# A change to a kernel

A Trainium2 kernel in raw Bass. Each change is traced through the code before it is run; then its result is given, and at the end why.

## The inputs

From the reference program:

~~~python
D_MODEL = 1024
BATCH = 1
SEQ = 128
DEPTH = 2
DEC_BATCH = 1
DEC_SEQ = 512
PAST_LEN = 128
GRID_W = 64
EPS = 1e-6
ROPE_THETA = 10000.0
CHUNK = 128
Q_BLOCK = 128
ATT_HEAD_DIM = 64
ATT_WIDTH = D_MODEL // 2
ATT_HEADS = ATT_WIDTH // ATT_HEAD_DIM
ATT_KV_HEADS = ATT_HEADS // 4
ATT_KV_WIDTH = ATT_KV_HEADS * ATT_HEAD_DIM
SSD_WIDTH = D_MODEL // 2
SSD_HEAD_DIM = 64
SSD_HEADS = SSD_WIDTH // SSD_HEAD_DIM
SSD_GROUPS = 2
SSD_STATE = 64
SSD_CONV = 5
SSD_XBC = SSD_WIDTH + 2 * SSD_GROUPS * SSD_STATE
L0_IN = ATT_WIDTH + 2 * ATT_KV_WIDTH + SSD_WIDTH + SSD_XBC + 2 * SSD_HEADS
RET_HEADS = 4
RET_QK_WIDTH = D_MODEL
RET_V_WIDTH = 2 * D_MODEL
RET_DK = RET_QK_WIDTH // RET_HEADS
RET_DV = RET_V_WIDTH // RET_HEADS
L1_IN = 2 * RET_QK_WIDTH + 2 * RET_V_WIDTH
D_FF = -(-8 * D_MODEL // (3 * 256)) * 256
kernel_name = "hybrid_ssd_gqa_retention_diffusion_step"
F32 = jnp.float32
~~~

The reference program's inputs, by name, type and shape:

~~~text
x_prompt: float32 [1, 128, 1024]
x_sample: float32 [1, 512, 1024]
c: float32 [1, 1024]
cache_k0: float32 [1, 128, 2, 64]
cache_v0: float32 [1, 128, 2, 64]
state_ssd0: float32 [1, 2, 8, 64, 64]
state_ret1: float32 [1, 2, 4, 256, 512]
c_ctx: float32 [1024]
l0_w_ada: float32 [1024, 6144]
l0_b_ada: float32 [6144]
l0_norm_mix: float32 [1024]
l0_norm_ffn: float32 [1024]
l0_w_in: float32 [1024, 2064]
l0_w_out: float32 [1024, 1024]
l0_q_gain: float32 [64]
l0_k_gain: float32 [64]
l0_conv_w: float32 [5, 768]
l0_conv_b: float32 [768]
l0_dt_bias: float32 [2, 8]
l0_a_log: float32 [2, 8]
l0_d_skip: float32 [8]
l0_ssd_gain: float32 [512]
l0_w_gate: float32 [1024, 2816]
l0_w_up: float32 [1024, 2816]
l0_w_down: float32 [2816, 1024]
l1_w_ada: float32 [1024, 6144]
l1_b_ada: float32 [6144]
l1_norm_mix: float32 [1024]
l1_norm_ffn: float32 [1024]
l1_w_in: float32 [1024, 6144]
l1_w_out: float32 [2048, 1024]
l1_decay: float32 [2, 4]
l1_ret_gain: float32 [2048]
l1_w_gate: float32 [1024, 2816]
l1_w_up: float32 [1024, 2816]
l1_w_down: float32 [2816, 1024]
final_norm: float32 [1024]
~~~

## The kernel

This version passes the check below. Parts that the changes do not touch are left out, as marked.

~~~python
import concourse.bass as bass
from concourse import mybir
from contextlib import ExitStack, contextmanager
P = 128
D = 1024
KT = D // P
N_CTX = 128
N_LAT = 512
N = N_CTX + N_LAT
TT = N // P
GRID_W = 64
LT = N_LAT // P
HALF = N // 2
PAST = 128
EPS = 1e-6
HD = 64
NH = 8
NKV = 2
ATT_W = NH * HD
KV_W = NKV * HD
QKV_W = ATT_W + 2 * KV_W
SSD_W = NH * HD
ST = SSD_W // P
XBC_T = ST + 2
TAPS = 5
PADDED = N + 8
RH = 4
DK = 256
DV = 512
VT = DV // P
STRIP = N_LAT + (LT - 1) * P
D_FF = 2816
FT = D_FF // P
CHUNKS = [(0, 8), (8, 8), (16, 6)]
W = 256
SLOT = KT * W
OFF_Z = QKV_W
OFF_X = OFF_Z + SSD_W
OFF_DT = OFF_X + XBC_T * P
DTS = 2 * NH
ATT_SCALE = HD ** -0.5
K_SCALE = DK ** -0.5
ADA_JOBS = 6 * D // W
NM, NF, FIN, COND, CONV_B, SSD_G, CONV_W = (0, 16), (8, 24), 32, 40, 56, 62, 66
N_ROWS = 96
SH, SC, GA = (0, 24), (8, 32), (16, 40)
class Line:
    def __init__(self, eng, own):
        self.e, self.last = eng, own
        self.made, self.took, self.turn, self.per = {}, {}, None, {}
    def value(self, name, n):
        return n if self.turn is None else n + self.turn * self.per.get(name, 0)
    def up(self, name, k=1):
        self.last = name
        return self.told(name, k)
    def told(self, name, k=1):
        self.made[name] = self.made.get(name, 0) + k
        return k
    def ended(self):
        return self.value(self.last, self.made[self.last])
    def next(self, name, k=1):
        self.took[name] = self.took.get(name, 0) + k
        return self.value(name, self.took[name])
    def due(self, name, behind):
        self.next(name)
        assert self.turn is None or self.took[name] > behind, name
        return self.took[name] > behind
    def now(self, name, behind=0):
        return self.value(name, self.took[name] - behind)
    def skip(self, name, k=1):
        self.took[name] = self.took.get(name, 0) + k
    @contextmanager
    def loop(self, turns, per):
        made, took = dict(self.made), dict(self.took)
        with self.e.Fori(0, turns) as i:
            self.turn, self.per = i, per
            yield i
        self.turn = None
        for now, was in ((self.made, made), (self.took, took)):
            for name in now:
                grown = now[name] - was.get(name, 0)
                assert grown in (0, per.get(name, 0)), (name, grown, per)
                now[name] += grown * (turns - 1)
SIGNALS = {
# ... lines 85 to 106 left out
    "a_ready cum_made cum_read": "log decays; their running sums made, copied",
    "xt_made xt_read bt_made bt_read cb_made cb_read": "x, B token-major and C.B, made and copied",
    "rows_made arg_ready diag_exp rows_read": "a head's sums along the tokens; the diagonal's exponents, exponentials; sums used",
    "m_ready y_made y_read": "a head's decayed C.B; its y made, copied",
    "wst_arg wst_exp bw_ready fs_made s_out_ready": "the steps of the prompt's final states",
    "aT_made aT_read y32_ready l0_mixed": "attention's output turned, read; y normed; all split",
    "silu_ready gu32_ready gu_hi gu_ready ffn_over": "SiLU(gate), its product with up, that one's parts; the FFN's buffers free",
    "head_used decay_exp arg1_ready strip_exp": "a head's small inputs used; decay rates, the strip's exponents and exponentials",
    "grow_ready grow_used wcol_ready": "decays along the tokens made, used; those of the prompt's keys",
    "qk_in rope_done v_in kp_made kw_ready": "q and k off the banks, rotated; v; the prompt's k turned, decayed",
    "score_made sc_ready y_part qg_ready state_done": "scores made, decayed, used; q decayed, times the cached state",
    "state_made fs_ready fs_out0 fs_out1": "a final state made, copied, in DRAM",
    "yr_read g_in z32_ready yg_hi yg_ready": "y copied; SiLU(g); their product and its parts",
    "final_ready out_T y_by_act y_by_dve": "half of the features normed; a piece turned, copied by ScalarE, by VectorE",
    "out": "a result is in DRAM",
}
class Floor:
    def __init__(self, nc):
        self.nc, self.at, self.top = nc, (nc.sbuf_base + 31) // 32 * 32, nc.sbuf_usable_end
    def __call__(self, name, shape, dt=mybir.dt.float32):
        size = 4
        for n in shape[1:]:
            size *= n
        t = self.nc.alloc_sbuf_tensor_at(name, shape, dt, offset=self.at)
        self.at += (size + 31) // 32 * 32
        assert self.at <= self.top, (name, self.at, self.top)
        return t
def trunk_kernel(nc, I, O):
    f32, f32r = mybir.dt.float32, mybir.dt.float32r
    ALU, ACT = mybir.AluOpType, mybir.ActivationFunctionType
    X = mybir.AxisListType.X
    ctx = ExitStack()
    with ctx:
# ... lines 140 to 142 left out
        h_hi, h_lo = sb("h_hi", [P, KT, N], f32r), sb("h_lo", [P, KT, N], f32r)
        h_end = sb.at
        raw = [sb(f"raw{s}", [P, SLOT]) for s in range(2)]
        w_hi = [sb(f"w_hi{s}", [P, SLOT], f32r) for s in range(2)]
        w_lo = [sb(f"w_lo{s}", [P, SLOT], f32r) for s in range(2)]
# ... lines 148 to 195 left out
        G_LEN = LT * (N_LAT + P)
# ... lines 197 to 220 left out
        v_tok = sb("v_tok", [P, TT, DV])
# ... lines 222 to 232 left out
        yR = qk
        sb.at = phase_at
        y_out = sb("y_out", [P, TT, D])
        acc = ctx.enter_context(nc.psum_tensor("acc", [P, 4, 512], f32))
        mix = ctx.enter_context(nc.psum_tensor("mix", [P, 4, 512], f32))
        accf, mixf = (t[:, :, :].rearrange("p a b -> p (a b)") for t in (acc, mix))
        ADA = mix[:, 3, 256:256 + 192].rearrange("p (l j c) -> p l j c", l=2, c=2)
        rB = mixf[:, 512:512 + N]
        ROWS = mix[0:4, 3, 0:W]
        S = {name: ctx.enter_context(nc.semaphore(name)) for names in SIGNALS for name in names.split()}
        block = ctx.enter_context(nc.Block())
        SEGS = [(0, slice(0, N_CTX), slice(0, N_CTX), 0),
                (0, slice(N_CTX, HALF), slice(N_CTX, HALF), 1),
                (1, slice(0, HALF), slice(HALF, N), 1)]
        PARTS = [(slice(0, N_CTX), 0), (slice(N_CTX, N), 1)]
        tok = lambda t: slice(t * P, (t + 1) * P)
        pad = lambda t: slice(0, P) if t == 0 else slice(4 + t * P, 4 + (t + 1) * P)
        LAT = slice(4 + P, 4 + P + N_LAT)
        pair = lambda r: acc[:, 2 * r:2 * r + 2, 0:HALF]
        halves = lambda t: t.rearrange("p (b n) -> p b n", b=2)
        units = [(t, h) for t in range(TT) for h in range(NH)]
        COPIER = ["y_by_act" if n < TT or n % 2 else "y_by_dve" for n in range(2 * TT)]
        copied = lambda n: COPIER[:n + 1].count(COPIER[n])
        @block.sync
        def _(eng):
            sp = Line(eng, "sp")
            job, ada = [0], [0]
            def kpn(w):
                return w.rearrange("(k p) n -> p k n", p=P)
            def load(dst, src, name):
                k = dst.shape[1]
                for a, b in ((0, k // 2), (k // 2, k)):
                    eng.dma_start(dst[:, a:b, :], src[:, a:b, :]).then_inc(S[name], sp.up(name, 16))
            def slot():
                s = job[0] % 2
                job[0] += 1
                if sp.due(f"w_lo{s}", 1):
                    eng.wait_ge(S[f"w_lo{s}"], sp.now(f"w_lo{s}", 1))
                return s
            def panel(src, cols=W):
                s = slot()
                k = src.shape[1]
                load(raw[s][:, 0:k * cols].rearrange("p (k n) -> p k n", n=cols), src, f"raw_in{s}")
            def gate_up(gate, up, f):
                s = slot()
                v = raw[s][:, :].rearrange("p (k n) -> p k n", n=W)
                for a, w in ((0, gate), (P, up)):
                    ins = eng.dma_start(v[:, :, a:a + P], kpn(w)[:, :, bass.ds(f, P)])
                    ins.then_inc(S[f"raw_in{s}"], sp.up(f"raw_in{s}", 16))
            def first_panel(n):
                dst = first_slots[n][:, :].rearrange("p (k n) -> p k n", n=W)
                load(dst, kpn(I["l0_w_ada"])[:, :, n * W:(n + 1) * W], f"first_in{n}")
            def ada_panel(w, n):
                s = ada[0] % 2
                ada[0] += 1
                if sp.due("ada_used", 2):
                    eng.wait_ge(S["ada_used"], sp.now("ada_used", 2))
                load(ada_raw[s][:, :].rearrange("p (k n) -> p k n", n=W), kpn(w)[:, :, bass.ds(n, W)], f"ada_in{s}")
# ... lines 291 to 306 left out
            def aside(dst, src, slow=False):
                eng.dma_start(dst, src, allow_slow_non_contiguous=slow).then_inc(S["l0_in"], sp.up("l0_in", 16))
# ... lines 309 to 328 left out
            for n in range(8, ADA_JOBS):
                s = n % 2
                if n < 10:
                    eng.wait_ge(S[f"w_lo{s}"], 4)
                else:
                    eng.wait_ge(S["ada_used"], n - 1)
# ... lines 335 to 358 left out
                    for j in range(4):
                        panel(kpn(down)[:, f0:f0 + nf, j * W:j * W + W])
            ffn(0)
            w_in, w_out = kpn(I["l1_w_in"]), I["l1_w_out"]
            per = {"raw_in0": 128, "raw_in1": 128, "w_lo0": 4, "w_lo1": 4}
            with sp.loop(RH, per) as h:
                panel(w_in[:, :, bass.ds(h * DK, W)])
                panel(w_in[:, :, bass.ds(h * DK + D, W)])
                for j in range(2):
                    panel(w_in[:, :, bass.ds(h * DV + j * W + 2 * D, W)])
                for j in range(2):
                    panel(w_in[:, :, bass.ds(h * DV + j * W + 4 * D, W)])
                for j in range(2):
                    panel(w_out.rearrange("(h k p) n -> p (h k) n", p=P, k=VT)[:, bass.ds(h * VT, VT), j * 2 * W:(j + 1) * 2 * W], 2 * W)
            ffn(1)
            for n in range(2 * TT):
                half, t = divmod(n, TT)
                eng.wait_ge(S[COPIER[n]], copied(n))
                cols = slice(half * 512, (half + 1) * 512)
                dst = O[0][0, :, cols] if t == 0 else O[1][0, (t - 1) * P:t * P, cols]
                eng.dma_start(dst, y_out[:, t, cols]).then_inc(S["out"], sp.up("out", 16))
            eng.wait_ge(S[sp.last], sp.ended())
            for b in range(2):
                eng.wait_ge(S[f"fs_out{b}"], 32 * RH)
        @block.tensor
        def _(eng):
# ... lines 385 to 387 left out
            def next_tile():
                r = tile[0] % 2
                tile[0] += 1
                if pe.due(f"acc_free{r}", 1):
                    eng.wait_ge(S[f"acc_free{r}"], pe.now(f"acc_free{r}", 1))
                return r
            def next_job():
                s = job[0] % 2
                job[0] += 1
                eng.wait_ge(S[f"w_lo{s}"], pe.next(f"w_lo{s}"))
                return s
            def tile_a(s, xh, xl, kts, col, cols=W, came=None, h_from=None):
                r = next_tile()
                for k in range(kts):
                    if came:
                        eng.wait_ge(S[came], pe.next(came))
                    if h_from is not None:
                        eng.wait_ge(S["h_ready"], h_from + k + 1)
                    for n, (w, x) in enumerate(((w_hi[s], xh), (w_hi[s], xl), (w_lo[s], xh))):
                        for b in range(2):
                            last = mm(acc[:, 2 * r + b, 0:HALF], w[:, k * cols + col:k * cols + col + P],
                                      x[:, k, b * HALF:(b + 1) * HALF],
                                      start=(k == 0 and n == 0), stop=(k == kts - 1 and n == 2))
                last.then_inc(S[f"acc_ready{r}"], pe.up(f"acc_ready{r}"))
            def first_pair(s):
                r = [next_tile() for _ in range(2)]
                for k in range(KT):
                    eng.wait_ge(S["h_ready"], pe.next("h_ready"))
                    for c in range(2):
                        for n, (w, x) in enumerate(((w_hi[s], h_hi), (w_hi[s], h_lo), (w_lo[s], h_hi))):
                            for b in range(2):
                                last = mm(acc[:, 2 * r[c] + b, 0:HALF], w[:, k * W + c * P:k * W + (c + 1) * P],
                                          x[:, k, b * HALF:(b + 1) * HALF],
                                          start=(k == 0 and n == 0), stop=(k == KT - 1 and n == 2))
                        if k == KT - 1:
                            last.then_inc(S[f"acc_ready{r[c]}"], pe.up(f"acc_ready{r[c]}"))
            def tile_b(s, t, came=None):
                r = next_tile()
                for k in range(KT):
                    if came:
                        eng.wait_ge(S[came], pe.next(came))
                    for n, (x, w) in enumerate(((h_hi, w_hi[s]), (h_hi, w_lo[s]), (h_lo, w_hi[s]))):
                        last = mm(acc[:, 2 * r, 0:W], x[:, k, tok(t)], w[:, k * W:(k + 1) * W],
                                  start=(k == 0 and n == 0), stop=(k == KT - 1 and n == 2))
                last.then_inc(S[f"acc_ready{r}"], pe.up(f"acc_ready{r}"))
            def ada_turn(l, n, rows=2):
                eng.wait_ge(S["row_in"], pe.next("row_in"))
                for c in range(2):
                    last = mm(ADA[:, l, bass.ds(n * 2 + c, 1), :].rearrange("p o c -> p (o c)"),
                              ada_row[0:rows, c * P:(c + 1) * P], ident[0:2, 0:2] if rows == 2 else fold[:, :], start=True, stop=True)
                last.then_inc(S["ada_turned"], pe.up("ada_turned"))
# ... lines 439 to 455 left out
            def split_ada_job(l, n, turn_rows):
                ada_turn(l, n - 1, turn_rows)
                eng.wait_ge(S["ada_lo"], pe.next("ada_lo"))
                for k in range(KT):
                    cols = slice(k * W, (k + 1) * W)
                    mm(ROWS, sc4[:, k, :], ada_hi[:, cols], start=(k == 0), stop=False)
                    last = mm(ROWS[0:2, :], sc4[:, k, 0:2], ada_lo[:, cols], start=False, stop=(k == KT - 1))
                last.then_inc(S["ada_used"], pe.up("ada_used"))
            def rms_sum():
                eng.wait_ge(S["sq_done"], pe.next("sq_done"))
                for t in range(TT):
                    last = mm(mixf[:, t:t + 1], sq_sum[:, tok(t)], ones[:, 0:1], start=True, stop=True)
                last.then_inc(S["stat"], pe.up("stat"))
            def rms_back():
                eng.wait_ge(S["rinv"], pe.next("rinv"))
                for t in range(TT):
                    last = mm(mixf[:, 512 + t * P:512 + (t + 1) * P],
                              stt[:, 4, t:t + 1].broadcast_to([P, P]), ident[:, :], start=True, stop=True)
                last.then_inc(S["rb"], pe.up("rb"))
            def rms():
                rms_sum()
                rms_back()
# ... lines 478 to 537 left out
            U = len(units)
# ... lines 539 to 584 left out
            for t in range(TT):
# ... lines 586 to 589 left out
                last.then_inc(S["xt_made"], pe.up("xt_made"))
            eng.transpose(acc[:, 2, 0:P], conv[:, ST, pad(0)], ident[:, :]).then_inc(S["bt_made"], pe.up("bt_made"))
            for g in range(2):
                B, C = (conv[HD * g:HD * g + HD, ST + m, :] for m in range(2))
# ... lines 594 to 662 left out
                def gate_up(f, s_, first):
                    s = next_job()
                    if first:
                        first_pair(s)
                    else:
                        tile_a(s, h_hi, h_lo, KT, 0)
                        tile_a(s, h_hi, h_lo, KT, P)
                    if l == 0:
                        split_ada_job(1, f + s_ + 2, 2 if first else 4)
# ... lines 672 to 683 left out
                    for j in range(4):
                        s = next_job()
                        tile_a(s, gu_hi, gu_lo, nf, 0, came="gu_ready" if j == 0 else None)
                        tile_a(s, gu_hi, gu_lo, nf, P)
            ffn(0)
            ada_turn(1, ADA_JOBS - 1, 4)
            rms()
            pe.skip("h_ready", KT)
            h_made = pe.now("h_ready")
            per = {"w_lo0": 4, "w_lo1": 4, "acc_free0": 13, "acc_free1": 13, "acc_ready0": 13, "acc_ready1": 13,
                   "rope_done": 1, "kp_made": 1, "kw_ready": 1, "head_in": 16 * 8, "score_made": 5, "sc_ready": 5,
                   "y_part": 5, "qg_ready": 2, "state_done": 2, "v_in": 1, "state_made": 4, "fs_ready": 4, "yr_read": 1,
                   "sq_done": 1, "stat": 1, "rinv": 1, "rb": 1, "yg_ready": 4}
            with pe.loop(RH, per):
                for j in range(2):
                    s = next_job()
                    for c in range(2):
                        tile_a(s, h_hi, h_lo, KT, c * P, h_from=h_made - KT if j == c == 0 else None)
                for j in range(2):
                    s = next_job()
                    for t in range(TT):
                        tile_b(s, t)
                eng.wait_ge(S["acc_free0"], pe.now("acc_free0"))
                eng.wait_ge(S["acc_free1"], pe.now("acc_free1"))
                eng.wait_ge(S["rope_done"], pe.next("rope_done"))
                for k in range(2):
                    last = eng.transpose(mix[:, 0, k * P:(k + 1) * P], qk[:, 2 + k, 0:P], ident[:, :])
                last.then_inc(S["kp_made"], pe.up("kp_made"))
                def score(J):
                    n = N_LAT if J < LT else N_CTX
                    i0, j0 = (N_CTX, (J + 1) * P) if J < LT else (0, 0)
                    for k in range(2):
                        last = mm(mix[:, 1 + J % 2, 0:n], qk[:, 2 + k, j0:j0 + P], qk[:, k, i0:i0 + n],
                                  start=(k == 0), stop=(k == 1))
                    last.then_inc(S["score_made"], pe.up("score_made"))
                def states(b):
                    eng.wait_ge(S["qg_ready"], pe.next("qg_ready"))
                    for v in range(VT):
                        for k in range(2):
                            last = mm(acc[:, v, :], S0[:, b, k, v * P:(v + 1) * P], qg[:, k, :],
                                      start=(b == 0 and k == 0), stop=(b == 1 and k == 1))
                    last.then_inc(S["state_done"], pe.up("state_done"))
                score(0)
                score(1)
                eng.wait_ge(S["head_in"], pe.next("head_in", 16 * 8))
                states(0)
                eng.wait_ge(S["v_in"], pe.next("v_in"))
                for J in range(LT + 1):
                    eng.wait_ge(S["sc_ready"], pe.next("sc_ready"))
                    if J == LT:
                        eng.wait_ge(S["kw_ready"], pe.next("kw_ready"))
                    for v in range(VT):
                        if J < LT:
                            last = mm(acc[:, v, :], v_tok[:, J + 1, v * P:(v + 1) * P], sc_sb[:, J % 2, :], start=False, stop=False)
                        else:
                            last = mm(mix[:, 0, v * P:(v + 1) * P], v_tok[:, 0, v * P:(v + 1) * P], sc_p[:, :], start=True, stop=True)
# ... lines 740 to 742 left out
                def final_state(n):
                    b, k = divmod(n, 2)
                    if n >= 2:
                        eng.wait_ge(S["fs_ready"], pe.next("fs_ready"))
                    ins = mm(mix[:, 1 + n % 2, :], kw[:, b, k * P:(k + 1) * P], v_tok[:, 0, :], start=True, stop=True)
                    ins.then_inc(S["state_made"], pe.up("state_made"))
                final_state(0)
                final_state(1)
# ... lines 751 to 757 left out
                tile_a(s, h_hi, h_lo, KT, P)
                eng.wait_ge(S["fs_ready"], pe.next("fs_ready", 2))
                rms_back()
                s = next_job()
# ... lines 762 to 779 left out
        def _(eng):
            ac = Line(eng, "act")
            act = eng.activation
            job, tile = [0], [0]
            def split_hi():
                s = job[0] % 2
                job[0] += 1
                eng.wait_ge(S[f"raw_in{s}"], ac.next(f"raw_in{s}", 32))
                act(w_hi[s][:, :], raw[s][:, :], ACT.Copy).then_inc(S[f"w_hi{s}"], ac.up(f"w_hi{s}"))
            def ada_rows(rows=2):
                eng.wait_ge(S["ada_used"], ac.next("ada_used"))
                act(ada_row[0:rows, :], ROWS[0:rows, :], ACT.Copy).then_inc(S["row_in"], ac.up("row_in"))
            def split_ada_hi(s):
                eng.wait_ge(S[f"ada_in{s}"], ac.next(f"ada_in{s}", 32))
                eng.wait_ge(S["ada_used"], ac.now("ada_used"))
                act(ada_hi[:, :], ada_raw[s][:, :], ACT.Copy).then_inc(S["ada_hi"], ac.up("ada_hi"))
            def tile_of():
                r = tile[0] % 2
                tile[0] += 1
                eng.wait_ge(S[f"acc_ready{r}"], ac.next(f"acc_ready{r}"))
                return r
            def pass_tiles(n):
                for _ in range(n - 1):
                    ac.skip(f"acc_ready{tile[0] % 2}")
                    tile[0] += 1
                tile_of()
            def root(n=TT):
                eng.wait_ge(S["mean"], ac.next("mean"))
                act(stt[:, 1, 0:n], stt[:, 0, 0:n], ACT.Sqrt).then_inc(S["root"], ac.up("root"))
            def modulate(l, m):
                for k in range(KT):
                    eng.wait_ge(S["normed"], ac.next("normed"))
                    for cols, c in PARTS:
                        ins = act(h_hi[:, k, cols], nbuf[k % 4][:, cols], ACT.Identity, bias=mod[l][:, SH[m] + k, c:c + 1])
                    ins.then_inc(S["h_hi"], ac.up("h_hi"))
            def small(dst, src):
                eng.dma_start(dst, src).then_inc(S["setup_in"], ac.up("setup_in", 16))
# ... lines 817 to 830 left out
            eng.wait_ge(S[ac.last], ac.ended())
            act(sc4[:, :, 0:2], scond[:, :, :], ACT.Copy).then_inc(S["sc_hi"], ac.up("sc_hi"))
            for n in range(6):
                ada_rows()
# ... lines 835 to 841 left out
            for j in range(8):
                if j == 3:
                    eng.wait_ge(S["l0_in"], ac.next("l0_in", 16 * 13))
                    act(dtw_hi[:, :, :], dtw[:, :, :], ACT.Copy).then_inc(S["dtw_hi"], ac.up("dtw_hi"))
                if j < 3:
                    for t in range(TT):
# ... lines 848 to 881 left out
                if j == 5:
                    r = tile_of()
                    act(halves(dtT), acc[0:DTS, 2 * r:2 * r + 2, 0:HALF], ACT.Copy).then_inc(S["act"], ac.up("act"))
                    eng.wait_ge(S[ac.last], ac.ended())
                    eng.sem_inc(S[f"acc_free{r}"], ac.told(f"acc_free{r}"))
# ... lines 887 to 903 left out
            eng.wait_ge(S["kT_made"], ac.next("kT_made"))
            act(kT[:, :], accf[:, 0:N + PAST], ACT.Copy).then_inc(S["act"], ac.up("act"))
            for t in range(TT):
                eng.wait_ge(S["qT_made"], ac.next("qT_made"))
# ... lines 908 to 939 left out
            for t in range(TT):
                eng.wait_ge(S["aT_made"], ac.next("aT_made"))
                ins = act(h_hi[:, 0:ST, tok(t)], acc[:, 2 + t % 2, :].rearrange("p (j n) -> p j n", j=4), ACT.Copy)
                ins.then_inc(S["h_hi"], ac.up("h_hi"))
            split_hi()
            pass_tiles(4)
            split_hi()
            root()
            for j in range(ST):
                eng.wait_ge(S["y32_ready"], ac.next("y32_ready"))
                act(h_hi[:, ST + j, :], y_buf[j % 2], ACT.Copy).then_inc(S["h_hi"], ac.up("h_hi"))
            pass_tiles(4)
            split_hi()
# ... lines 953 to 984 left out
                        pass_tiles(2)
                        if not (l == 1 and f0 == CHUNKS[-1][0] and j >= 2):
                            split_hi()
            for s in range(2):
                ac.skip(f"ada_in{s}", 32)
            ffn(0)
            root()
            eng.wait_ge(S["gain_ready"], ac.next("gain_ready"))
            modulate(1, 0)
            per = {"acc_ready0": 13, "acc_ready1": 13, "acc_free0": 9, "acc_free1": 9, "raw_in0": 128, "raw_in1": 128,
                   "w_hi0": 4, "w_hi1": 4, "qk_in": 1, "v_in": 1, "head_in": 128, "decay_exp": 1, "arg1_ready": 1, "strip_exp": 1,
                   "grow_used": 2, "grow_ready": 2, "wcol_ready": 1, "mean": 1, "root": 1, "z32_ready": 4, "yg_hi": 4, "yg_ready": 4,
                   "g_in": 4, "state_made": 4, "fs_ready": 4, "fs_out0": 32, "fs_out1": 32, "act": 18}
            with ac.loop(RH, per):
                for j in range(2):
                    for c in range(2):
                        r = tile_of()
                        ins = act(halves(qk[:, 2 * j + c, :]), pair(r), ACT.Copy, scale=1.0 if j == 0 else K_SCALE)
                        ins.then_inc(S["act"], ac.up("act"))
                        eng.wait_ge(S[ac.last], ac.ended())
                        eng.sem_inc(S[f"acc_free{r}"], ac.told(f"acc_free{r}"))
                    split_hi()
                    if j == 0:
                        eng.wait_ge(S["head_in"], ac.next("head_in", 128))
                        act(acol[:, :], acol[:, :], ACT.Exp).then_inc(S["decay_exp"], ac.up("decay_exp"))
                eng.wait_ge(S[ac.last], ac.ended())
                eng.sem_inc(S["qk_in"], ac.told("qk_in"))
                eng.wait_ge(S["arg1_ready"], ac.next("arg1_ready"))
                act(strip[:, :], strip[:, :], ACT.Exp).then_inc(S["strip_exp"], ac.up("strip_exp"))
                act(grow[:, :], ramp[:, 0, :], ACT.Exp, scale=acol[:, 0:1]).then_inc(S["grow_ready"], ac.up("grow_ready"))
                for b in range(2):
                    ins = act(wcol[:, b:b + 1], pcol[:, b:b + 1], ACT.Exp, scale=acol[:, b:b + 1])
                ins.then_inc(S["wcol_ready"], ac.up("wcol_ready"))
                for j in range(2):
                    for t in range(TT):
                        r = tile_of()
                        act(v_tok[:, t, j * W:(j + 1) * W], acc[:, 2 * r, 0:W], ACT.Copy).then_inc(S["act"], ac.up("act"))
                        eng.wait_ge(S[ac.last], ac.ended())
                        eng.sem_inc(S[f"acc_free{r}"], ac.told(f"acc_free{r}"))
                    split_hi()
                eng.wait_ge(S[ac.last], ac.ended())
                eng.sem_inc(S["v_in"], ac.told("v_in"))
                eng.wait_ge(S["grow_used"], ac.next("grow_used"))
                act(grow[:, :], ramp[:, 1, :], ACT.Exp, scale=acol[:, 1:2]).then_inc(S["grow_ready"], ac.up("grow_ready"))
                eng.wait_ge(S["grow_used"], ac.next("grow_used"))
                for n in range(4):
                    eng.wait_ge(S["state_made"], ac.next("state_made"))
                    if n >= 2:
                        eng.wait_ge(S[f"fs_out{n % 2}"], ac.next(f"fs_out{n % 2}", 16))
                    act(tbuf[:, n % 2, 0:DV], mix[:, 1 + n % 2, :], ACT.Copy).then_inc(S["fs_ready"], ac.up("fs_ready"))
                def y_high(v):
                    eng.wait_ge(S["z32_ready"], ac.next("z32_ready"))
                    act(yg_hi[:, v, :], h32[:, :], ACT.Copy).then_inc(S["yg_hi"], ac.up("yg_hi"))
                for v in range(VT):
                    r = tile_of()
# ... lines 1040 to 1046 left out
                    eng.sem_inc(S["g_in"], ac.told("g_in"))
# ... lines 1048 to 1069 left out
        def _(eng):
            v = Line(eng, "dve")
            tt, ts, st3 = eng.tensor_tensor, eng.tensor_scalar, eng.scalar_tensor_tensor
            job, tile = [0], [0]
            def split_lo():
                s = job[0] % 2
                job[0] += 1
                eng.wait_ge(S[f"w_hi{s}"], v.next(f"w_hi{s}"))
                ins = tt(w_lo[s][:, :], raw[s][:, :], w_hi[s][:, :].bitcast(f32), ALU.subtract)
                ins.then_inc(S[f"w_lo{s}"], v.up(f"w_lo{s}"))
            def pass_tiles(n):
                for _ in range(n):
                    v.skip(f"acc_ready{tile[0] % 2}")
                    tile[0] += 1
            def tile_of():
                r = tile[0] % 2
                tile[0] += 1
                eng.wait_ge(S[f"acc_ready{r}"], v.next(f"acc_ready{r}"))
                return r
            def square_in(src, first):
                if first:
                    tt(sq_sum[:, :], src, src, ALU.mult).then_inc(S["dve"], v.up("dve"))
                    eng.wait_ge(S[v.last], v.ended())
                else:
                    tt(sq[:, :], src, src, ALU.mult).then_inc(S["dve"], v.up("dve"))
                    eng.wait_ge(S[v.last], v.ended())
                    tt(sq_sum[:, :], sq_sum[:, :], sq[:, :], ALU.add).then_inc(S["dve"], v.up("dve"))
                    eng.wait_ge(S[v.last], v.ended())
            def inverse_root(n, name="dve"):
                m, r, y, t, out = (stt[:, i, 0:n] for i in range(5))
                eng.wait_ge(S["root"], v.next("root"))
                eng.reciprocal(y, r).then_inc(S["dve"], v.up("dve"))
                eng.wait_ge(S[v.last], v.ended())
                tt(t, y, y, ALU.mult).then_inc(S["dve"], v.up("dve"))
                eng.wait_ge(S[v.last], v.ended())
                tt(t, t, m, ALU.mult).then_inc(S["dve"], v.up("dve"))
                eng.wait_ge(S[v.last], v.ended())
                ts(t, t, -0.5, 1.5, ALU.mult, ALU.add).then_inc(S["dve"], v.up("dve"))
                eng.wait_ge(S[v.last], v.ended())
                tt(out, y, t, ALU.mult).then_inc(S[name], v.up(name))
            def rms_to_inverse(width, before=None):
                eng.wait_ge(S[v.last], v.ended())
                eng.sem_inc(S["sq_done"], v.told("sq_done"))
                if before:
                    before()
                eng.wait_ge(S["stat"], v.next("stat"))
                ts(stt[:, 0, 0:TT], mixf[:, 0:TT], 1.0 / width, EPS, ALU.mult, ALU.add).then_inc(S["mean"], v.up("mean"))
                inverse_root(TT, "rinv")
            def rms(width, meanwhile=None):
                rms_to_inverse(width)
                if meanwhile:
                    meanwhile()
                eng.wait_ge(S["rb"], v.next("rb"))
            def modulate(l, m):
                def normed(k):
                    for cols, c in PARTS:
                        ins = st3(nbuf[k % 4][:, cols], xT[:, k, cols], gain[l][m][:, k, c:c + 1], rB[:, cols], ALU.mult, ALU.mult)
                    ins.then_inc(S["normed"], v.up("normed"))
                normed(0)
                for k in range(KT):
                    if k + 1 < KT:
                        if k >= 3:
                            eng.wait_ge(S["h_ready"], v.made["h_ready"] - 2)
                        normed(k + 1)
                    eng.wait_ge(S["normed"], v.made["normed"] - (k + 1 < KT))
                    eng.wait_ge(S["h_hi"], v.next("h_hi"))
                    for cols, c in PARTS:
                        ins = st3(h_lo[:, k, cols], nbuf[k % 4][:, cols], mod[l][:, SH[m] + k, c:c + 1],
                                  h_hi[:, k, cols].bitcast(f32), ALU.add, ALU.subtract)
                    ins.then_inc(S["h_ready"], v.up("h_ready"))
                eng.wait_ge(S[v.last], v.ended())
            def mods(l, a, b):
                tt(mod[l][:, a:b, :], ADA[:, l, a:b, :],
                         b_ada[:, l, a:b].unsqueeze(2).broadcast_to([P, b - a, 2]), ALU.add).then_inc(S["mod_read"], v.up("mod_read"))
                eng.wait_ge(S[v.last], v.ended())
            def gains(l, m):
                row = (NM, NF)[m][l]
                for c in range(2):
                    ins = st3(gain[l][m][:, :, c], mod[l][:, SC[m]:SC[m] + KT, c], 1.0, vec[:, row:row + KT], ALU.add, ALU.mult)
                return ins
            def into_x(l, m, d, squares=True):
                r = tile_of()
                for b, src, dst, c in SEGS:
                    ins = st3(xT[:, d, dst], acc[:, 2 * r + b, src], mod[l][:, GA[m] + d, c:c + 1], xT[:, d, dst], ALU.mult, ALU.add)
                ins.then_inc(S["dve"], v.up("dve"))
                eng.wait_ge(S[v.last], v.ended())
                eng.sem_inc(S[f"acc_free{r}"], v.told(f"acc_free{r}"))
                eng.wait_ge(S[v.last], v.ended())
                if squares:
                    square_in(xT[:, d, :], d == 0)
# ... lines 1160 to 1272 left out
            U = len(units)
# ... lines 1274 to 1323 left out
            def y_in(h):
                eng.wait_ge(S["y_made"], v.next("y_made"))
                dst = yT[HD * (h % 2):HD * (h % 2) + HD, h // 2, :]
                eng.tensor_copy(dst[:, 0:N_CTX], mix[0:HD, 2, (h % 2) * P:(h % 2 + 1) * P])
                ins = eng.tensor_copy(dst[:, N_CTX:], mix[0:HD, h % 2, :])
                ins.then_inc(S["y_read"], v.up("y_read"))
            for h in range(NH):
# ... lines 1331 to 1367 left out
                eng.wait_ge(S["rows_read"], v.next("rows_read"))
                eng.wait_ge(S["dve"], v.made["dve"])
                for J in range(LT):
                    if J < LT - 1:
# ... lines 1372 to 1396 left out
            for t in range(TT):
                eng.wait_ge(S["aT_made"], v.next("aT_made"))
                eng.wait_ge(S["h_hi"], v.next("h_hi"))
                ins = tt(h_lo[:, 0:ST, tok(t)], acc[:, 2 + t % 2, :].rearrange("p (j n) -> p j n", j=4), h_hi[:, 0:ST, tok(t)].bitcast(f32), ALU.subtract)
                ins.then_inc(S["aT_read"], v.up("aT_read"))
# ... lines 1402 to 1420 left out
            def y_normed(j):
                ins = st3(y_buf[j % 2], zT[:, j, :], vec[:, SSD_G + j:SSD_G + j + 1], rB, ALU.mult, ALU.mult)
                ins.then_inc(S["y32_ready"], v.up("y32_ready"))
            y_normed(0)
            for j in range(ST):
                if j + 1 < ST:
                    y_normed(j + 1)
                eng.wait_ge(S["h_hi"], v.next("h_hi"))
                ins = tt(h_lo[:, ST + j, :], y_buf[j % 2], h_hi[:, ST + j, :].bitcast(f32), ALU.subtract)
                ins.then_inc(S["h_ready"], v.up("h_ready"))
# ... lines 1431 to 1474 left out
            def layer1_modulation():
                eng.wait_ge(S["ada_turned"], v.next("ada_turned", 24))
                mods(1, 0, 48)
                gains(1, 0)
                gains(1, 1).then_inc(S["gain_ready"], v.up("gain_ready"))
                eng.wait_ge(S[v.last], v.ended())
            rms(D, layer1_modulation)
            modulate(1, 0)
            eng.wait_ge(S["l1_in"], v.next("l1_in", 16 * 5))
            eng.wait_ge(S[v.last], v.ended())
            eng.sem_inc(S["head_used"], v.told("head_used"))
            per = {"acc_ready0": 13, "acc_ready1": 13, "acc_free0": 4, "acc_free1": 4, "w_hi0": 4, "w_hi1": 4, "w_lo0": 4, "w_lo1": 4,
                   "head_in": 128, "decay_exp": 1, "arg1_ready": 1, "strip_exp": 1, "grow_ready": 2, "grow_used": 2, "wcol_ready": 1,
                   "qk_in": 1, "rope_done": 1, "kp_made": 1, "kw_ready": 1, "score_made": 5, "sc_ready": 5, "y_part": 5,
                   "qg_ready": 2, "state_done": 2, "yr_read": 1,
                   "sq_done": 1, "stat": 1, "mean": 1, "root": 1, "rinv": 1, "rb": 1,
                   "g_in": 4, "z32_ready": 4, "yg_hi": 4, "yg_ready": 4, "head_used": 1}
            per["dve"] = 45
            flat = lambda a: a.rearrange("p a n -> p (a n)")
            with v.loop(RH, per):
                split_lo()
# ... lines 1496 to 1509 left out
                split_lo()
                eng.wait_ge(S["qk_in"], v.next("qk_in"))
                for m in range(2):
                    a, b = qk[:, 2 * m, N_CTX:], qk[:, 2 * m + 1, N_CTX:]
# ... lines 1514 to 1518 left out
                    tt(a, r[0], r[1], ALU.subtract)
                    tt(b, r[2], r[3], ALU.add).then_inc(S["rope_done" if m else "dve"], v.up("rope_done" if m else "dve"))
                    eng.wait_ge(S[v.last], v.ended())
                eng.wait_ge(S["strip_exp"], v.next("strip_exp"))
                ins = tt(strip[:, (LT - 1) * P:LT * P], strip[:, (LT - 1) * P:LT * P], ident[:, :], ALU.add)
                ins.then_inc(S["dve"], v.up("dve"))
                eng.wait_ge(S[v.last], v.ended())
                def decayed(b):
                    eng.wait_ge(S["grow_ready"], v.next("grow_ready"))
                    ins = tt(qg[:, :, :], qk[:, 0:2, N_CTX:], grow[:, :].unsqueeze(1).broadcast_to([P, 2, N_LAT]), ALU.mult)
                    ins.then_inc(S["qg_ready"], v.up("qg_ready"))
                    eng.wait_ge(S[v.last], v.ended())
                    eng.sem_inc(S["grow_used"], v.told("grow_used"))
                decayed(0)
                for j in range(2):
                    pass_tiles(TT)
                    split_lo()
                eng.wait_ge(S["kp_made"], v.next("kp_made"))
                eng.wait_ge(S["wcol_ready"], v.next("wcol_ready"))
                for b in range(2):
                    ins = ts(kw[:, b, :], mix[:, 0, 0:DK], wcol[:, b:b + 1], None, ALU.mult)
                ins.then_inc(S["kw_ready"], v.up("kw_ready"))
                for J in range(LT + 1):
                    eng.wait_ge(S["score_made"], v.next("score_made"))
                    if J == 0:
                        eng.wait_ge(S[v.last], v.ended())
# ... lines 1545 to 1556 left out
                eng.tensor_copy(yR[:, :, 0:N_CTX], mix[:, 0, :].rearrange("p (a n) -> p a n", a=VT))
                eng.tensor_copy(yR[:, :, N_CTX:], acc[:, :, :]).then_inc(S["yr_read"], v.up("yr_read"))
                eng.wait_ge(S[v.last], v.ended())
                for j in range(VT):
# ... lines 1561 to 1566 left out
                for n in range(VT):
                    eng.wait_ge(S["g_in"], v.next("g_in"))
                    tt(h32[:, :], tbuf[:, n % 2, :], yR[:, n, :], ALU.mult).then_inc(S["z32_ready"], v.up("z32_ready"))
                    eng.wait_ge(S[v.last], v.ended())
# ... lines 1571 to 1595 left out
        def _(eng):
# ... lines 1597 to 1606 left out
            with po.loop(RH, per) as h:
# ... lines 1608 to 1620 left out
                for n in range(4):
                    b, k = divmod(n, 2)
                    eng.wait_ge(S["fs_ready"], po.next("fs_ready"))
                    eng.sem_inc(S["pool_go"], 1)
                    ins = eng.dma_start(one(O[5][0, b, o, k * P:(k + 1) * P, :]), tbuf[:, n % 2, 0:DV])
# ... lines 1626 to 1628 left out
_INS = ["x_prompt", "x_sample", "c", "cache_k0", "cache_v0", "state_ssd0", "state_ret1", "c_ctx",
# ... lines 1630 to 1633 left out
_OUTS = [(1, N_CTX, D), (1, N_LAT, D), (1, N_CTX, NKV, HD), (1, N_CTX, NKV, HD),
# ... lines 1635 to 1641 left out
    def rope(dim):
        f = dim // 4
        inv = np.float32(10000.0) ** (-np.arange(f, dtype=np.float32) / np.float32(f))
        ang = np.concatenate([row[:, None] * inv, col[:, None] * inv], axis=1).astype(np.float32)
        return np.stack([np.cos(ang.astype(np.float64)), np.sin(ang.astype(np.float64))])
# ... lines 1647 to 1654 left out
def kernel(**inputs):
# ... lines 1656 to 1660 left out
    arrays, ins, outs = {}, {}, []
    given = {name: _np.ascontiguousarray(inputs[name]) for name in _INS}
    for name, a in {**given, **_constants()}.items():
        arrays[f"in_{name}_dram"] = a
        ins[name] = nc.dram_tensor(f"in_{name}_dram", a.shape, _mybir.dt.from_np(a.dtype), kind="ExternalInput").ap()
    for i, shape in enumerate(_OUTS):
        outs.append(nc.dram_tensor(f"out_{i}_dram", shape, _mybir.dt.float32, kind="ExternalOutput").ap())
# ... lines 1668 to 1671 left out
~~~

## The check

Each version is built for the chip and then run in the instruction-level simulator with its race detector on. The run must end, and the outputs must be finite and agree with the reference within bounds. A version can fail by a data race, a semaphore race, a deadlock, NaN or inf, wrong values, a read of memory that it has not written, or a refusal by the build. The simulator fills memory that was never written with NaN and refuses most reads of bytes that still belong to an earlier tile.

## Change 1, to the kernel above

~~~diff
--- before.py
+++ after.py
@@ -113,7 +113,7 @@
     "silu_ready gu32_ready gu_hi gu_ready ffn_over": "SiLU(gate), its product with up, that one's parts; the FFN's buffers free",
     "head_used decay_exp arg1_ready strip_exp": "a head's small inputs used; decay rates, the strip's exponents and exponentials",
     "grow_ready grow_used wcol_ready": "decays along the tokens made, used; those of the prompt's keys",
-    "qk_in rope_done v_in kp_made kw_ready": "q and k off the banks, rotated; v; the prompt's k turned, decayed",
+    "qk_in rope_done v_half v_made v_in kp_made kw_ready": "q and k off the banks, rotated; v made over half of the features; a tile of v made; v off the banks; the prompt's k turned, decayed",
     "score_made sc_ready y_part qg_ready state_done": "scores made, decayed, used; q decayed, times the cached state",
     "state_made fs_ready fs_out0 fs_out1": "a final state made, copied, in DRAM",
     "yr_read g_in z32_ready yg_hi yg_ready": "y copied; SiLU(g); their product and its parts",
@@ -239,6 +239,7 @@
         ADA = mix[:, 3, 256:256 + 192].rearrange("p (l j c) -> p l j c", l=2, c=2)
         rB = mixf[:, 512:512 + N]
         ROWS = mix[0:4, 3, 0:W]
+        V_BANKS = [acc[:, t, :] for t in range(4)] + [mix[:, 3, :]]
         S = {name: ctx.enter_context(nc.semaphore(name)) for names in SIGNALS for name in names.split()}
         block = ctx.enter_context(nc.Block())
         SEGS = [(0, slice(0, N_CTX), slice(0, N_CTX), 0),
@@ -365,7 +366,7 @@
                 panel(w_in[:, :, bass.ds(h * DK, W)])
                 panel(w_in[:, :, bass.ds(h * DK + D, W)])
                 for j in range(2):
-                    panel(w_in[:, :, bass.ds(h * DV + j * W + 2 * D, W)])
+                    panel(w_in[:, j * KT // 2:(j + 1) * KT // 2, bass.ds(h * DV + 2 * D, DV)], DV)
                 for j in range(2):
                     panel(w_in[:, :, bass.ds(h * DV + j * W + 4 * D, W)])
                 for j in range(2):
@@ -690,7 +691,7 @@
             rms()
             pe.skip("h_ready", KT)
             h_made = pe.now("h_ready")
-            per = {"w_lo0": 4, "w_lo1": 4, "acc_free0": 13, "acc_free1": 13, "acc_ready0": 13, "acc_ready1": 13,
+            per = {"w_lo0": 4, "w_lo1": 4, "acc_free0": 8, "acc_free1": 8, "acc_ready0": 8, "acc_ready1": 8, "v_half": 1, "v_made": TT,
                    "rope_done": 1, "kp_made": 1, "kw_ready": 1, "head_in": 16 * 8, "score_made": 5, "sc_ready": 5,
                    "y_part": 5, "qg_ready": 2, "state_done": 2, "v_in": 1, "state_made": 4, "fs_ready": 4, "yr_read": 1,
                    "sq_done": 1, "stat": 1, "rinv": 1, "rb": 1, "yg_ready": 4}
@@ -699,12 +700,20 @@
                     s = next_job()
                     for c in range(2):
                         tile_a(s, h_hi, h_lo, KT, c * P, h_from=h_made - KT if j == c == 0 else None)
+                for r in range(2):
+                    eng.wait_ge(S[f"acc_free{r}"], pe.now(f"acc_free{r}"))
                 for j in range(2):
                     s = next_job()
                     for t in range(TT):
-                        tile_b(s, t)
-                eng.wait_ge(S["acc_free0"], pe.now("acc_free0"))
-                eng.wait_ge(S["acc_free1"], pe.now("acc_free1"))
+                        for k in range(KT // 2):
+                            x, cols = j * KT // 2 + k, slice(k * DV, (k + 1) * DV)
+                            for n, (a, w) in enumerate(((h_hi, w_hi[s]), (h_hi, w_lo[s]), (h_lo, w_hi[s]))):
+                                last = mm(V_BANKS[t], a[:, x, tok(t)], w[:, cols],
+                                          start=(x == 0 and n == 0), stop=(x == KT - 1 and n == 2))
+                        if j == 1:
+                            last.then_inc(S["v_made"], pe.up("v_made"))
+                    if j == 0:
+                        last.then_inc(S["v_half"], pe.up("v_half"))
                 eng.wait_ge(S["rope_done"], pe.next("rope_done"))
                 for k in range(2):
                     last = eng.transpose(mix[:, 0, k * P:(k + 1) * P], qk[:, 2 + k, 0:P], ident[:, :])
@@ -991,10 +1000,10 @@
             root()
             eng.wait_ge(S["gain_ready"], ac.next("gain_ready"))
             modulate(1, 0)
-            per = {"acc_ready0": 13, "acc_ready1": 13, "acc_free0": 9, "acc_free1": 9, "raw_in0": 128, "raw_in1": 128,
+            per = {"acc_ready0": 8, "acc_ready1": 8, "acc_free0": 4, "acc_free1": 4, "v_half": 1, "v_made": TT, "raw_in0": 128, "raw_in1": 128,
                    "w_hi0": 4, "w_hi1": 4, "qk_in": 1, "v_in": 1, "head_in": 128, "decay_exp": 1, "arg1_ready": 1, "strip_exp": 1,
                    "grow_used": 2, "grow_ready": 2, "wcol_ready": 1, "mean": 1, "root": 1, "z32_ready": 4, "yg_hi": 4, "yg_ready": 4,
-                   "g_in": 4, "state_made": 4, "fs_ready": 4, "fs_out0": 32, "fs_out1": 32, "act": 18}
+                   "g_in": 4, "state_made": 4, "fs_ready": 4, "fs_out0": 32, "fs_out1": 32, "act": 8}
             with ac.loop(RH, per):
                 for j in range(2):
                     for c in range(2):
@@ -1015,15 +1024,13 @@
                 for b in range(2):
                     ins = act(wcol[:, b:b + 1], pcol[:, b:b + 1], ACT.Exp, scale=acol[:, b:b + 1])
                 ins.then_inc(S["wcol_ready"], ac.up("wcol_ready"))
-                for j in range(2):
-                    for t in range(TT):
-                        r = tile_of()
-                        act(v_tok[:, t, j * W:(j + 1) * W], acc[:, 2 * r, 0:W], ACT.Copy).then_inc(S["act"], ac.up("act"))
-                        eng.wait_ge(S[ac.last], ac.ended())
-                        eng.sem_inc(S[f"acc_free{r}"], ac.told(f"acc_free{r}"))
-                    split_hi()
-                eng.wait_ge(S[ac.last], ac.ended())
-                eng.sem_inc(S["v_in"], ac.told("v_in"))
+                eng.wait_ge(S["v_half"], ac.next("v_half"))
+                split_hi()
+                for t in range(TT):
+                    eng.wait_ge(S["v_made"], ac.next("v_made"))
+                    ins = act(v_tok[:, t, :], V_BANKS[t], ACT.Copy)
+                ins.then_inc(S["v_in"], ac.up("v_in"))
+                split_hi()
                 eng.wait_ge(S["grow_used"], ac.next("grow_used"))
                 act(grow[:, :], ramp[:, 1, :], ACT.Exp, scale=acol[:, 1:2]).then_inc(S["grow_ready"], ac.up("grow_ready"))
                 eng.wait_ge(S["grow_used"], ac.next("grow_used"))
@@ -1483,7 +1490,7 @@
             eng.wait_ge(S["l1_in"], v.next("l1_in", 16 * 5))
             eng.wait_ge(S[v.last], v.ended())
             eng.sem_inc(S["head_used"], v.told("head_used"))
-            per = {"acc_ready0": 13, "acc_ready1": 13, "acc_free0": 4, "acc_free1": 4, "w_hi0": 4, "w_hi1": 4, "w_lo0": 4, "w_lo1": 4,
+            per = {"acc_ready0": 8, "acc_ready1": 8, "acc_free0": 4, "acc_free1": 4, "w_hi0": 4, "w_hi1": 4, "w_lo0": 4, "w_lo1": 4,
                    "head_in": 128, "decay_exp": 1, "arg1_ready": 1, "strip_exp": 1, "grow_ready": 2, "grow_used": 2, "wcol_ready": 1,
                    "qk_in": 1, "rope_done": 1, "kp_made": 1, "kw_ready": 1, "score_made": 5, "sc_ready": 5, "y_part": 5,
                    "qg_ready": 2, "state_done": 2, "yr_read": 1,
@@ -1530,9 +1537,8 @@
                     eng.wait_ge(S[v.last], v.ended())
                     eng.sem_inc(S["grow_used"], v.told("grow_used"))
                 decayed(0)
-                for j in range(2):
-                    pass_tiles(TT)
-                    split_lo()
+                split_lo()
+                split_lo()
                 eng.wait_ge(S["kp_made"], v.next("kp_made"))
                 eng.wait_ge(S["wcol_ready"], v.next("wcol_ready"))
                 for b in range(2):
~~~

### Trace

1. Hunks in order.
   - SIGNALS gains `v_half` and `v_made`.
   - `V_BANKS` names acc banks 0 to 3 and mix bank 3.
   - Sync: the two v panels become [P, 4, 512] halves of the contraction.
   - PE `per`: acc counts 13 to 8, `v_half` 1, `v_made` 5.
   - PE body: the `acc_free` waits move in front of the v products; `tile_b` gives way to five products accumulated over two panels.
   - ACT `per`: acc_ready 8, acc_free 4, act 8.
   - ACT body: ten half copies become five whole copies; `v_in` rides on the last.
   - DVE `per`: acc_ready 8; `pass_tiles(TT)` is dropped twice.

2. Panels. `j * KT // 2` gives 0 and 4, and the ends are 4 and 8. So src is [P, 4, 512], and `raw[s][:, 0:k * cols]` takes 4*512 = 2048 elements, exactly `SLOT = KT * W`. `load` splits k as 0:2 and 2:4 and still issues two DMAs, 32 on `raw_in`. Eight panels a turn put four on each slot, 128. The PE's `slice(k * DV, (k + 1) * DV)` reads the same layout, with k = 0..3 and x = 0..3, then 4..7. Layout and counts agree.

3. Are the new matmuls legal? Each output is 128 partitions by 512 fp32, one whole 2 KiB bank, within the limit the Trainium skill states for one matmul. `start` is set at x == 0, n == 0 only (panel 0), and `stop` at x == 7, n == 2. Each of the five groups has a bank to itself, so interleaving cannot clear another's written bits. The split of three products hi*hi, hi*lo, lo*hi matches `tile_b`. Values are right if the banks stay undisturbed.

4. Counts. Tiles per turn were 4 (q, k) + 10 (v) + 4 (g) + 8 (out) = 26, or 13 per r. Without v there are 16, or 8. Removing ten keeps the parity, so r restarts at 0. ACT frees were 2+5+2 = 9 per r and are now 4; the DVE frees 4 per r; the sum 8 matches the PE. `act` goes 18 - 10 = 8. `v_half` is made once and `v_made` five times, and each is taken as often. No assertion in `loop` fails on these.

5. Could mix bank 3 still be needed by ADA or ROWS? `mods(1, 0, 48)` copies the layer 1 columns out, and `modulate(1, 0)` raises `h_ready` after it on the DVE. The loop's first tile waits `h_from + k + 1`. In the loop, `rB` spans mixf 512..1151 (banks 1, 2), scores use banks 1 and 2, kp and the prompt's y bank 0, final states banks 1 and 2. Bank 3 is free, and the next turn's write follows this turn's PE wait on `v_in`. That question closes.

6. Could a v product overwrite q or k banks not yet copied? Turn 0: four tiles, then waits on `pe.now("acc_free0")` and `pe.now("acc_free1")`, which equal every tile taken, including the two of this turn on each r. ACT raises them after `eng.wait_ge(S[ac.last], ac.ended())`. A later turn waits on the same total plus turn*8. The entry to the v products is closed.

7. Weight slots. Job 2 (first v panel) sits in slot 0, job 3 in slot 1. ACT's `split_hi` for job 4 rewrites `w_hi[0]` after `v_half`, which is attached to the last matmul of job 2. The one for job 5 rewrites `w_hi[1]` after the fifth `v_made`, the last matmul of job 3. The DVE's two `split_lo` wait on those `w_hi`, so `w_lo` is safe too. Jobs 2 and 3 are split during q and k, so no cycle forms: PE job 3 does not need ACT's job 4 split.

8. `v_tok`. ACT copies `V_BANKS[t]` after `v_made` t+1. `v_in` is attached to the fifth copy, and the Trainium skill gives ScalarE a strict FIFO queue with updates fired on completion. PE waits `v_in` before the first read of `v_tok` at J = 0. Last turn's PE reads precede this turn's `v_made` in PE order. Reading `v_tok` is closed.

9. Now the exit from the banks: who waits until ACT has read acc 0 to 3? The removed pair of `acc_free` waits stood after the v tiles and did that. PE order now is: fifth `v_made`, wait `rope_done`, two transposes, `kp_made`, `score(0)`, `score(1)`, wait `head_in`, `states(0)`, then `eng.wait_ge(S["v_in"], ...)`. `states(0)` writes `acc[:, v, :]` for v = 0..3 with `start=(b == 0 and k == 0)`, so it overwrites the v sums. The `v_in` wait comes one line too late for it.

10. Does another wait in between carry the order?
    - `rope_done`: the DVE raises it after `qk_in`, which ACT gives before the v copies.
    - `qg_ready`, first of the turn: from `decayed(0)`, which follows the first `grow_ready`, raised by ACT ahead of `v_half`. The DVE runs `decayed(0)` before its two `split_lo`, so it does not hear of ACT's later `w_hi` either.
    - `head_in`: loads of a head's small inputs; ACT itself waits for it before its `acol` exponential, before the v copies.
    - The scores wait on nothing, and `sc_ready` is only taken after `v_in`.

    None follows a copy of `V_BANKS`.

11. Run turn 0. ACT after `v_half` goes into `split_hi`, which waits for `raw_in0` of job 4, a DMA of unrelated timing. Meanwhile PE does all of job 3, raises `v_made` to 5, transposes, scores, and starts `states(0)` at acc bank 0. ACT may still have to copy bank 0. With a prompt DMA the copies may keep pace, yet no semaphore says so; the same holds in turns 1 to 3. A PE write and an ACT read of one bank and quadrant, unordered, is a memory race, and the Trainium skill names simultaneous access by two engines a PSUM collision.

12. Weighing. Shapes, counts, weight slots, mix bank 3 and the reads of `v_tok` hold. The exit of acc banks 0 to 3 does not: ACT's reads of `V_BANKS[0..3]` and the PE writes of `states(0)` have no path between them in any turn. The missing order is certain on every schedule, while wrong values depend on timing. With the race detector on, the forecast is a data race, first met in head 0 at `states(0)`.

Verdict before the run: it fails with a data race (chance of passing: 4 in 100).

### Result

The version failed with a data race.

~~~text
PsumBankConflict: PSUM bank conflict (core 0): PE WRITE(acc) and the earlier Activation READ(acc) both use PSUM bank 0, partitions 0-31, and nothing orders them: the earlier instruction is Activation instruction #425 and engine PE is only synchronized with Activation instructions through #421.
Prior Instruction I-9459 : ACT Activation wait:S[v_made]>=R[Activation_tmp_9456] out=[dt.float32@v_tok_135_set:[[2560, 128], [1, 512]]] in=[dt.float32@acc_set:[[2048, 128], [1, 512]], 0, 1, 0] func=ActivationFunctionType.Copy 
Current Instruction I-6003 :  PE Matmult wait:S[qg_ready]>=R[PE_tmp_6000] out=[dt.float32@acc_set:[[2048, 128], [1, 512]]] in=[dt.float32@qg_134_set:[[1024, 128], [1, 512]], dt.float32@S0_132_set:[[2048, 128], [1, 128]]] start_tensor_calc=True stop_tensor_calc=False tile_size=(128, 128) tile_position=(0, 0) 
~~~

## Trying a fix

Step 9 found this fault. ACT I-9459, a `V_BANKS` copy into `v_tok`, reads acc bank 0; PE I-6003, the first matmul of `states(0)`, overwrites it. ACT instruction #425 is unordered, PE knowing only #421, because the `v_in` wait stands after `states(0)`.

~~~diff
--- before.py
+++ after.py
@@ -736,6 +736,6 @@
                 score(1)
                 eng.wait_ge(S["head_in"], pe.next("head_in", 16 * 8))
+                eng.wait_ge(S["v_in"], pe.next("v_in"))
                 states(0)
-                eng.wait_ge(S["v_in"], pe.next("v_in"))
                 for J in range(LT + 1):
                     eng.wait_ge(S["sc_ready"], pe.next("sc_ready"))
~~~

`v_in` completes with the fifth copy on ScalarE's FIFO queue, so waiting for it before `states(0)` puts all reads of acc banks 0 to 3 ahead of the overwrite in every turn. No count changes. ACT reaches `v_in` using panels, `v_half` and `v_made`, none of which needs `states(0)`, so a deadlock is unlikely. What remains is a second conflict in lines left out, hidden by this early stop. Chance of passing: 88 in 100.

The patched version passed the check.

The pass confirms that waiting on `v_in` before `states(0)` ends the conflict without deadlock and uncovers no second fault; the patched version was not run on a chip. The patch cures the fault and keeps the whole change. It gives up the overlap of `states(0)` with ACT's copies, the fifth included, which reads mix bank 3. A signal on the fourth copy, waited on there, would also serve.

## Why change 1 failed

The deciding rule, from the Trainium skill's PSUM page and enforced by the check, is that two engines' accesses to one bank and quadrant need an order between them. The page lists a PE write against a ScalarE read as a collision in which the reader mostly gets wrong data, and v could be overwritten before its copy, so a chip run is at risk; not run.

Before the change, the two `acc_free` waits after the v tiles gave that order.

The trace in hindsight. The forecast was right. Steps 9 and 10 decided it, and both hold: the `v_in` wait stands after `states(0)`, and no PE wait ahead of those writes follows an ACT copy of `V_BANKS`. The patched version's pass supports the simulator side of steps 2 to 8. What step 10 says `head_in` carries, and the slot numbers in step 7, rest partly on left-out lines. That head 0 meets the fault first, in steps 11 and 12, is likely; the message gives no turn.

To carry over. When a result moves into PSUM banks that a later accumulation group reuses, and the old bank-free waits move with it, check that the first later write to each bank is ordered, directly or through another engine, after the last copy out of that bank. A wait placed only before the copied data's first use is too late if that write comes ahead of it.
